# A change to a kernel

A Trainium2 kernel in raw Bass. Each change is traced through the code before it is run; then its result is given, and at the end why.

## The inputs

From the reference program:

~~~python
D_MODEL = 1024
BATCH = 1
SEQ = 512
DEPTH = 1
MIX_WIDTH = D_MODEL
NSA_WIDTH = MIX_WIDTH // 2
NSA_HEAD_DIM = 64
NSA_HEADS = NSA_WIDTH // NSA_HEAD_DIM
NSA_KV_HEADS = 2
NSA_GROUP = NSA_HEADS // NSA_KV_HEADS
NSA_KV_WIDTH = NSA_KV_HEADS * NSA_HEAD_DIM
CMP_STRIDE = 16
CMP_BLOCK = 2 * CMP_STRIDE
CMP_HIDDEN = 4 * NSA_HEAD_DIM
SEL_BLOCK = 64
N_SELECT = 16
WINDOW = 512
Q_BLOCK = 128
FORCED_SCORE = 1.0e4
MLSTM_WIDTH = MIX_WIDTH - NSA_WIDTH
MLSTM_HEADS = 4
MLSTM_V_DIM = MLSTM_WIDTH // MLSTM_HEADS
MLSTM_QK_DIM = MLSTM_V_DIM // 2
MLSTM_QK_WIDTH = MLSTM_HEADS * MLSTM_QK_DIM
MLSTM_CHUNK = 64
CONV_WIDTH = 4
REL_BUCKETS = 32
REL_MAX_DISTANCE = 128
MEM_TOKENS = 256
XATTN_HEADS = 4
XATTN_HEAD_DIM = D_MODEL // XATTN_HEADS
D_FF = -(-8 * D_MODEL // (3 * 256)) * 256
NORM_EPS = 1e-6
NEG_INF = -1.0e30
IN_WIDTH = sum(IN_SIZES)
IN_OFFSETS = tuple(int(o) for o in np.cumsum(IN_SIZES)[:-1])
DEPTH_2 = 2
N_A = DEPTH_2 // 2
N_B = DEPTH_2 - N_A
N_HEADS = 16
def setup_inputs(seed=0):
    out = dict(first_inputs(seed))
    for name, value in second_inputs(seed + 1).items():
        if name != "x":
            out[name + "_2"] = value
    return out
def setup_inputs(seed=0):
    import zlib
    import numpy as np
    out = dict(_drawn_inputs(seed))
    spreads = {}
    factors = {'cmp_pos_k': 8.0,
     'cmp_pos_v': 6.615,
     'conv_b': 5.522,
     'mlstm_norm': 3.57,
     'mix_norm_post': 3.404,
     'xattn_norm_pre': 4.263,
     'mem_norm': 2.747,
     'xattn_norm_post': 4.194,
     'ffn_norm_pre': 3.757,
     'ffn_norm_post': 5.925,
     'ffn1_norm_2': 8.0,
     'mix_norm_2': 8.0,
     'ffn2_norm_2': 8.0,
     'conv_b_pw1_2': 59.51,
     'conv_b_dw_2': 53.205,
     'conv_ln_g_2': 45.592,
     'conv_ln_b_2': 64.0,
     'conv_b_pw2_2': 61.584,
     'kv_norm_2': 26.468,
     'final_norm_2': 8.698}
    for name, (base, spread) in spreads.items():
        noise = np.random.default_rng([zlib.crc32(name.encode()), seed]).standard_normal(out[name].shape)
        drawn = base * np.exp(spread * noise) if base else spread * noise
        out[name] = __import__('jax').numpy.asarray(drawn.astype(out[name].dtype))
    for name, factor in factors.items():
        out[name] = (out[name] * factor).astype(out[name].dtype)
    return out
~~~

## The kernel

This version passes the check below. Parts that the changes do not touch are left out, as marked.

~~~python
import concourse.bass as bass
import numpy as np
from concourse import mybir
from contextlib import ExitStack
P = 128
D, S, MEM, DFF = 1024, 512, 256, 2816
HALF = 256
KC = D // P
FC = DFF // P
TB = S // P
DH = 64
NCMP = S // 16 - 1
GW = 2 * NCMP + 2
TAPS = 31
# ... lines 15 to 17 left out
NSA_ITEMS = [(half, qb, br) for half in range(2) for qb in range(TB) for br in range(3)]
# ... lines 19 to 21 left out
STICK = 2 * S + S // 2
UNIT = KC * P
RING = 4
DN_KS = [(0, 8), (8, 8), (16, 6)]
GT, MI, MF = 0, 32, 64
HBM_BIAS = P + S
STAGES = [("in", 24, 24), ("cmp", 8, 0), ("out", 8, 8), ("xkv", 16, 16), ("xq", 8, 8), ("xo", 8, 8),
          ("gu0", 44, 44), ("dn0", 24, 8), ("gu1", 44, 44), ("dn1", 24, 8), ("pw1", 16, 16),
# ... lines 30 to 40 stand in the diff
           ("final_norm", 8), ("b_pw1", 16), ("b_dw", 8), ("ln_g", 8), ("ln_b", 8), ("b_pw2", 8),
           ("w_dw", 8 * TAPS), ("conv_w", 16), ("conv_b", 4), ("mlstm_norm", 4), ("pos_k", 16),
           ("pos_v", 16)]
CONSTS = [("ident", P), ("ones", P), ("minus_ones", P), ("mask_from_query", P), ("minus_from_here", P), ("not_after", P),
          ("pick", 4 * P), ("to_row", 16), ("has_block", 1), ("one", 1), ("zero", 1), ("norm_eps", 1), ("ln_eps", 1)]
def starts(sizes):
    found, at = {}, 0
    for name, size, *_ in sizes:
        found[name], at = at, at + size
    return found, at
U0, UNITS = starts(STAGES)
B0, _ = starts([(n, b) for n, _, b in STAGES])
# ... lines 53 to 62 stand in the diff
    for i in range(min(peel, n)):
        yield i
    if n > peel:
        with eng.Fori(peel, n) as i:
            yield i
class Steps:
    def __init__(self, eng, sem):
        self.eng, self.sem, self.base, self.n = eng, sem, 0, 0
    def done(self, instruction):
        self.eng.wait_ge(self.sem, self.mark(instruction))
# ... lines 73 to 76 left out
    def loop(self, n, per, peel=0):
        first = self.base + self.n
# ... lines 79 to 82 left out
        self.base, self.n = first + n * per, 0
def block_program(nc, t, out):
    f32, f32r = mybir.dt.float32, mybir.dt.float32r
    ALU, ACT, AX = mybir.AluOpType, mybir.ActivationFunctionType, mybir.AxisListType
    mult, add, sub, amax, amin = ALU.mult, ALU.add, ALU.subtract, ALU.max, ALU.min
    ctx = ExitStack()
    with ctx:
# ... lines 90 to 92 left out
        def sem(name):
            return ctx.enter_context(nc.semaphore(name))
        def dram(name, shape):
            return nc.dram_tensor(name, shape, f32).ap()
        w_raw, w_hi, w_lo = sb("w_raw", RING * UNIT), sb("w_hi", RING * UNIT, f32r), sb("w_lo", RING * UNIT, f32r)
        x = sb("x", KC * S)
        vec, cst = sb("vec", NVEC), sb("cst", NCST)
        rB = sb("rB", S)
        sq, acc = sb("sq", 2 * S), sb("acc", S)
        t0, t1 = sb("t0", S), sb("t1", S)
# ... lines 103 to 105 left out
        h_hi, h_lo = sb("h_hi", KC * S, f32r), sb("h_lo", KC * S, f32r)
# ... lines 107 to 155 left out
        bank = [banks[i // 4][:, (i % 4) * S:(i % 4 + 1) * S] for i in range(8)]
        bias_dram, qkv_dram = dram("bias_by_distance", (8, HBM_BIAS)), dram("stick_qkv", (KC, P, 3, S))
        raw_in = [sem(f"raw_in{i}") for i in range(RING)]
        w_hi_made, w_lo_made = sem("w_hi_made"), sem("w_lo_made")
        w_used = sem("w_used")
        evacuated = sem("evacuated")
        op_hi, op_lo = sem("op_hi"), sem("op_lo")
        f_hi, f_lo = sem("f_hi"), sem("f_lo")
        squared, summed = sem("squared"), sem("summed")
        stat_done, root_done, r_done = sem("stat_done"), sem("root_done"), sem("r_done")
# ... lines 166 to 171 stand in the diff
        rel_in, bias_psum, bias_sb, bias_out, toep_in = (sem(n) for n in ("rel_in", "bias_psum", "bias_sb", "bias_out", "toep_in"))
        v_ready, v_turned, v_stored = sem("v_ready"), sem("v_turned"), sem("v_stored")
        conv_in, gates_in, gates_turned, gates_out = (sem(n) for n in ("conv_in", "gates_in", "gates_turned", "gates_out"))
        gathered, hid_done, hid_bias, hid_act, cmp_proj, cmp_out = (sem(n) for n in ("gathered", "hid_done", "hid_bias", "hid_act", "cmp_proj", "cmp_out"))
        n_q, n_qk, n_add, n_exp, n_scaled, n_turned, n_pT, n_pv = (sem("nsa_" + n) for n in ("q", "qk", "add", "exp", "scaled", "turned", "pT", "pv"))
        m_row, m_col, m_colout, m_bc, m_floor, m_qk, m_diag, m_decay, m_weight, m_pv, m_h, m_sq, m_sum, m_root = (
            sem("ml_" + n) for n in ("row", "col", "colout", "bc", "floor", "qk", "diag", "decay", "weight", "pv", "h", "sq", "sum", "root"))
        m_soft, m_inv, m_factor, n_seen = sem("ml_soft"), sem("ml_inv"), sem("ml_factor"), sem("nsa_seen")
        x_qk, x_max, x_exp, x_scaled, x_turned, x_pT, x_pv = (sem("x_" + n) for n in ("qk", "max", "exp", "scaled", "turned", "pT", "pv"))
        c_glu, c_diag, c_pe, c_taps, c_product_made, c_product_used, c_conv, c_cent, c_norm = (
            sem("c_" + n) for n in ("glu", "diag", "pe", "taps", "product_made", "product_used", "conv", "cent", "norm"))
# ... lines 183 to 185 left out
        gb_in, bias_fill, pad_done, gather_part, gates_part, m_abs = (sem(n) for n in ("gb_in", "bias_fill", "pad_done", "gather_part", "gates_part", "ml_abs"))
        def cut(tile, k, w=S):
            return tile[:, bass.ds(k * w, w)]
        def col(name, c=0):
            return vec[:, bass.ds(c + VEC[name], 1)]
        def const(name, rows=P, lo=0, hi=None):
            size = dict(CONSTS)[name]
            return cst[0:rows, CST[name] + lo:CST[name] + (size if hi is None else hi)]
        ident = const("ident")
        ml_rows = [sq[0:4, 0:S], rB[0:4, :], sq[0:4, S:2 * S], acc[0:4, :], t0[0:4, :], t1[0:4, :]]
        def taps_done(pair, i, s):
# ... lines 197 to 202 stand in the diff
            def load_x(i):
                sp.dma_start(cut(x, i, 2 * S), t["x"][:, 2 * i:2 * i + 2].rearrange("p c n -> p (c n)")).then_inc(x_in[i], 16)
            load_x(0)
            sp.dma_start(vec[:], t["vectors"]).then_inc(vec_in, 16)
            load_x(1)
            def load(slot, src, q):
                u = 4 * q + slot
                if not (isinstance(q, int) and u < RING):
                    sp.wait_ge(w_lo_made, u - 3)
                width = src.shape[-1]
                sp.dma_start(w_raw[:, slot * UNIT:slot * UNIT + width], src).then_inc(raw_in[slot], 16)
            def flat(w):
                return w.rearrange("u p k n -> u p (k n)")
            def stage(name, w):
                w = flat(w)
                q0 = U0[name] // RING
                for it in rounds(sp, w.shape[0] // RING):
                    for j in range(RING):
                        load(j, w[bass.ds(RING * it + j, 1)].rearrange("u p n -> (u p) n"), q0 + it)
# ... lines 222 to 273 left out
        def _(pe):
# ... lines 275 to 279 left out
            def unit(q, j, dst, ks, hi, lo, start, stop, n=S, made=None, wait=op_lo):
                slot, q = j % RING, q + j // RING
                pe.wait_ge(w_lo_made, 4 * q + slot + 1)
                for i, k in enumerate(ks):
                    if made is not None:
                        pe.wait_ge(wait, made + k + 1)
                    at = slot * UNIT + i * P
                    parts = ((w_hi, hi), (w_lo, hi), (w_hi, lo))
                    for m, (w, o) in enumerate(parts):
                        last = columns_by_half(dst, w[:, at:at + P], o, k * n, n, start and i == 0 and m == 0,
                                               stop and i == len(ks) - 1 and m == 2)
                last.then_inc(w_used, 1)
            def bank_free(b):
                if not (isinstance(b, int) and b < 4):
                    pe.wait_ge(evacuated, b - 3)
            def feature_sum(name, n=S):
                pe.wait_ge(summed, SUM0[name] + 9)
                nc.tensor.matmul(bank[7][:, 0:n], const("ones"), acc[:, 0:n], start=True, stop=True).then_inc(stat_done, 1)
            def dense(name, hi, lo, operand, norm=None, n=S):
                for it in rounds(pe, stage_blocks[name] // 4, peel=1):
                    for j in range(4):
                        bank_free(B0[name] + 4 * it + j)
                        first = isinstance(it, int) and it == 0 and j == 0
                        unit(U0[name] // 4 + it, j, bank[j], range(KC), hi, lo, True, True, n,
# ... lines 304 to 309 stand in the diff
                        b, r = divmod(j, 3)
                        k0, kn = DN_KS[r]
                        if r == 0:
                            bank_free(B0[name] + 4 * it + b)
                        first = isinstance(it, int) and it == 0 and b == 0
                        unit(U0[name] // 4 + 3 * it, j, bank[b], range(k0, k0 + kn), a_hi, a_lo, r == 0, r == 2,
                             made=FC * f if first else None, wait=f_lo)
# ... lines 317 to 321 left out
            for b in range(22):
# ... lines 323 to 326 left out
                if b - 1 in V_IN:
# ... lines 328 to 332 left out
                    src = (t0, t1)[idx % 2]
# ... lines 334 to 438 left out
                nc.tensor.matmul(bank[6 + hd % 2][:, kb * P:S], const("ones"), src, start=kb == 0,
                                 stop=kb == 3).then_inc(m_pv, 1)
# ... lines 441 to 512 left out
            for s in range(16 + 2):
# ... lines 514 to 522 left out
                if r >= 0:
# ... lines 524 to 531 left out
                    if qb == 3:
                        pe.wait_ge(x_pT, r + 1)
                        for dv in range(2):
                            c = 2 * hd + dv
                            if c >= 2:
                                pe.wait_ge(op_lo, R0["xo"] + c - 1)
                            for k in range(2):
                                last = nc.tensor.matmul(bank[4 + dv][:], vx[:, k * D + c * P:k * D + (c + 1) * P],
# ... lines 540 to 551 stand in the diff
                if j % 2 == 0:
                    pe.wait_ge(c_glu, c + 1)
                    pe.wait_ge(c_diag, c + 1)
                    if not (isinstance(pair, int) and pair == 0):
# ... lines 556 to 561 left out
            for it in rounds(pe, KC // 2, peel=2):
                first = isinstance(it, int) and it == 0
                for j in range(4):
                    bank_free(B0["pw1"] + 4 * it + j)
                    unit(U0["pw1"] // 4 + it, j, bank[j], range(KC), h_hi, h_lo, True, True,
                         made=R0["pw1"] if first and j == 0 else None)
# ... lines 568 to 576 left out
                last = nc.tensor.matmul(bank[7][:], const("ones"), cut(cv, c), start=c == 0, stop=c == KC - 1)
# ... lines 578 to 658 left out
        def _(act):
            steps = Steps(act, act_step)
            def split(name, it, per, j):
                q, slot = U0[name] // RING + it * (per // RING) + j // RING, j % RING
                if isinstance(q, int) and 4 * q + slot >= UNITS:
                    return
                act.wait_ge(raw_in[slot], 16 * (q + 1))
                if not (isinstance(q, int) and q == 0):
                    act.wait_ge(w_used, 4 * q + slot - 3)
                nc.scalar.activation(cut(w_hi, slot, UNIT), cut(w_raw, slot, UNIT), ACT.Copy).then_inc(w_hi_made, 1)
            def chunk(norm, c, k, gain, src=x, hi=h_hi, n=S):
                if not (isinstance(c, int) and c == 0 and NORM[norm] == 0):
                    act.wait_ge(summed, SUM0[norm] + c)
                nc.scalar.activation(sq[:, (k % 2) * S:(k % 2) * S + n], cut(src, c, n), ACT.Square).then_inc(squared, 1)
                if gain is not None:
                    nc.scalar.activation(cut(hi, c, n), cut(src, c, n), ACT.Copy, scale=col(gain, c)).then_inc(op_hi, 1)
# ... lines 675 to 690 stand in the diff
                        act.wait_ge(evacuated, B0[name] + 4 * it + j)
# ... lines 692 to 698 stand in the diff
                        c = 4 * it + j // 3
# ... lines 700 to 709 stand in the diff
                chunk("mix", c, c, "mix_norm_pre")
                if c % 4 == 3:
                    split("in", 0, 4, c // 4)
            act.wait_ge(cst_in, 16)
            for u in range(24):
                split("in", 0, 4, u + 2)
                if u == 0:
                    root("mix")
# ... lines 718 to 817 left out
            for s in range(16 + 2):
# ... lines 819 to 825 left out
                if r >= 0:
                    hd, qb = divmod(r, TB)
# ... lines 828 to 830 left out
                    for k in range(2):
                        at = ((hd % 2) * 2 + k) * S + qb * P
                        last = nc.scalar.activation(pxT[:, at:at + P], bank[2 + r % 2][:, k * P:(k + 1) * P], ACT.Copy)
                    last.then_inc(x_pT, 1)
                    if qb == 3:
# ... lines 836 to 852 stand in the diff
                    s, i = divmod(n, TAPS_POOL)
                    c, k = 2 * pair + s, TAPS_PE + i
                    at = 2 * TAPS_POOL * pair + n
                    if i == 0:
                        act.wait_ge(c_glu, c + 1)
                    if not (isinstance(pair, int) and pair == 0 and n < 2):
                        act.wait_ge(c_product_used, at - 1)
                    nc.scalar.activation(cut(c_product, n % 2), u_conv[:, bass.ds(c * (S + PAD) + k, S)], ACT.Identity,
                                         scale=col("w_dw", c * TAPS + k),
                                         bias=col("b_dw", c) if i == 0 else const("zero")).then_inc(c_product_made, 1)
            def diagonals(c, slot):
# ... lines 864 to 869 left out
            def glu(it, j):
                first = isinstance(it, int) and it == 0
# ... lines 872 to 962 left out
        def _(dve):
            steps = Steps(dve, dve_step)
            V = nc.vector
            def split(name, it, per, j):
                q, slot = U0[name] // RING + it * (per // RING) + j // RING, j % RING
                if isinstance(q, int) and 4 * q + slot >= UNITS:
                    return
                dve.wait_ge(w_hi_made, 4 * q + slot + 1)
                V.tensor_tensor(cut(w_lo, slot, UNIT), cut(w_raw, slot, UNIT), cut(w_hi, slot, UNIT).bitcast(f32), sub).then_inc(w_lo_made, 1)
            def lo_part(operand, c, gain, src=x, hi=h_hi, lo=h_lo, n=S):
                dve.wait_ge(op_hi, R0[operand] + c + 1)
                hi_c = cut(hi, c, n).bitcast(f32)
                if gain is None:
                    V.tensor_tensor(cut(lo, c, n), cut(src, c, n), hi_c, sub).then_inc(op_lo, 1)
                else:
                    V.scalar_tensor_tensor(cut(lo, c, n), cut(src, c, n), col(gain, c), hi_c, mult, sub).then_inc(op_lo, 1)
            def factor(name, dst=rB, n=S):
                dve.wait_ge(root_done, NORM[name] + 1)
                return V.reciprocal(dst[:, 0:n], dst[:, 0:n])
            def scaled(dst, src, r=None, by=None):
                r = rB[:] if r is None else r
# ... lines 984 to 1015 stand in the diff
                        c = 4 * it + j // 3
                        V.scalar_tensor_tensor(cut(x, c), bank[j // 3][:], by, cut(x, c), mult, add).then_inc(evacuated, 1)
                        if gain is None:
                            return
                        lo_part(operand, c, gain)
                stage(name, None, result, per=12, peel=2 if name == "dn4" else 0)
            def post_chunk(c, yb, gain):
# ... lines 1023 to 1035 stand in the diff
                dve.wait_ge(v_turned, i + 1)
                V.tensor_copy(dst, bank[5 + par][:, 0:n].rearrange("p (b f) -> p b f", f=P)).then_inc(v_stored, 1)
            V.memset(r_bias[:, 0:P], NEG).then_inc(bias_fill, 1)
            dve.wait_ge(vec_in, 16)
            for c in range(KC):
                dve.wait_ge(x_in[c // 2], 16)
                lo_part("mix", c, "mix_norm_pre")
                if c % 4 == 3:
                    split("in", 0, 4, c // 4)
# ... lines 1045 to 1053 left out
            for b in range(22):
# ... lines 1055 to 1057 left out
                src = bank[b % 4][:]
# ... lines 1059 to 1275 left out
            for s in range(16 + 1):
# ... lines 1277 to 1280 left out
                if r >= 0:
                    dve.wait_ge(x_exp, r + 1)
                    inv = small[:, 16 + r % 2:17 + r % 2]
                    steps.done(V.reciprocal(inv, small[:, 12 + r % 2:13 + r % 2]))
                    V.tensor_scalar(cut(px, r % 3, MEM), cut(px, r % 3, MEM), inv, None, mult).then_inc(x_scaled, 1)
                if s >= 6 and s % 4 == 2 or s == 16:
                    heads = [(s - 6) // 4] if s < 16 else [3]
                    for hd in heads:
                        for dv in range(2):
# ... lines 1290 to 1306 stand in the diff
                for i in range(i0, i1):
                    for s in range(2):
                        c = 2 * pair + s
                        cv_c = cut(cv, c)
# ... lines 1311 to 1315 left out
                        if i == TAPS_DVE:
                            dve.wait_ge(c_pe, c + 1)
                            done = V.tensor_tensor(cv_c, cv_c, bank[4 + s][:], add)
                        else:
                            u, w = u_conv[:, bass.ds(c * (S + PAD) + k, S)], col("w_dw", c * TAPS + k)
                            if i == 0:
                                done = V.tensor_scalar(cv_c, u, w, None, mult)
                            else:
                                done = V.scalar_tensor_tensor(cv_c, u, w, cv_c, mult, add)
# ... lines 1325 to 1413 left out
        def _(pool):
            G = nc.gpsimd
# ... lines 1416 to 1418 left out
            def sum_chunks(name, n=S):
                base = SUM0[name]
                if NORM[name]:
                    pool.wait_ge(stat_done, NORM[name])
                G.memset(acc[:, 0:n], 0.0).then_inc(summed, 1)
                for c in range(KC):
# ... lines 1425 to 1430 stand in the diff
            pool.dma_start(bias_dram, r_bias[0:8, :]).then_inc(bias_out, 16)
            pool.wait_ge(bias_out, 16)
            pool.dma_start(toep[:].rearrange("p (h n) -> p h n", n=S),
                           bass.AP(tensor=bias_dram.tensor, offset=1, ap=[[1, P], [HBM_BIAS, 8], [1, S]])).then_inc(toep_in, 16)
            pool.wait_ge(op_lo, R0["ml"] + 4)
            pool.dma_start(mem[:], t["mem"].rearrange("p c n -> p (c n)")).then_inc(mem_in, 16)
# ... lines 1437 to 1446 stand in the diff
                    acc_c = cut(c_acc, c % 2)
                    for i in range(1, TAPS_POOL):
                        n = c * TAPS_POOL + i
                        if i > 1:
                            pool.wait_ge(c_product_used, n)
                        elif pair:
                            pool.wait_ge(c_conv, c - 1)
                        pool.wait_ge(c_product_made, n + 1)
                        G.tensor_tensor(acc_c, cut(c_product, (n - 1) % 2) if i == 1 else acc_c, cut(c_product, n % 2),
                                        add).then_inc(c_product_used, 2 if i == 1 else 1)
# ... lines 1457 to 1490 left out
    made = {
        "ident": np.eye(P, dtype=np.float32), "ones": one, "minus_ones": -one,
        "mask_from_query": (r[None, :] >= r[:, None]) * np.float32(-1e30),
        "minus_from_here": -(r[:, None] >= r[None, :]).astype(np.float32),
        "not_after": np.where(r[:, None] > r[None, :], np.float32(NEG), np.float32(0)),
        "to_row": np.repeat(np.eye(4, dtype=np.float32).reshape(1, 16), P, axis=0),
# ... lines 1497 to 1513 left out
    nq, kc, vc, ks, vs, kw, vw, gt, mq, mk, mv, mi, mf, mo = parts
# ... lines 1515 to 1521 left out
    half = lambda m: np.split(m, 2, axis=1)
# ... lines 1523 to 1554 left out
~~~

## The check

Each version is built for the chip and then run in the instruction-level simulator with its race detector on. The run must end, and the outputs must be finite and agree with the reference within bounds. A version can fail by a data race, a semaphore race, a deadlock, NaN or inf, wrong values, a read of memory that it has not written, or a refusal by the build. The simulator fills memory that was never written with NaN and refuses most reads of bytes that still belong to an earlier tile.

## Change 1, to the kernel above

~~~diff
--- before.py
+++ after.py
@@ -30,11 +30,26 @@
           ("pw2", 8, 8), ("gu2", 44, 44), ("dn2", 24, 8), ("kv", 16, 16), ("gu3", 44, 44),
           ("dn3", 24, 8), ("q", 8, 8), ("o", 8, 8), ("gu4", 44, 44), ("dn4", 24, 8)]
 OPERANDS = [("mix", 8), ("cmp", 2), ("nsa", 4), ("ml", 4), ("mem", 8), ("xq", 8), ("xo", 8),
-            ("gu0", 8), ("gu1", 8), ("pw1", 8), ("pw2", 8), ("gu2", 8), ("kv", 8), ("gu3", 8),
+            ("gu0", 16), ("gu1", 16), ("pw1", 8), ("pw2", 8), ("gu2", 8), ("kv", 8), ("gu3", 8),
             ("q", 8), ("o", 8), ("gu4", 8)]
-NORMS = [("mix", 1), ("mem", 1), ("post_mix", 1), ("xq", 1), ("post_x", 1), ("gu0", 1),
-         ("post_ffn", 1), ("gu1", 1), ("pw1", 1), ("ln_mean", 0), ("ln_var", 1), ("gu2", 1),
-         ("kv", 1), ("q", 1), ("gu4", 1), ("final", 1)]
+SQUARES = {"post_x": [("y", None, c) for c in range(4)] + [("y", 0, c) for c in range(4, 8)]
+           + [("y", 1, 4), ("y", 1, 5), ("x", 0, 0), ("y", 1, 6), ("x", 0, 1), ("y", 1, 7), ("x", 0, 2), ("x", 0, 3)]
+           + [("x", 1, p) for p in range(4)],
+           "post_ffn": [("y", None, c) for c in range(7)] + [("y", 0, 7), ("x", 0, 0), ("y", 1, 7)]
+           + [("x", 0, p) for p in range(1, 4)] + [("x", 1, p) for p in range(4)]}
+def square_counts(items):
+    found, squares, sums, ends = {}, 0, 1, []
+    for i, (kind, half, at) in enumerate(items):
+        n = 1 if kind == "y" else 2
+        sums += n + (kind == "x" and at == 0)
+        squares += n
+        ends.append(sums)
+        found[(kind, half, at)] = (i % 2, squares, sums, ends[i - 2] if i >= 2 else 0)
+    return found, squares, sums
+COUNTS = {n: square_counts(items) for n, items in SQUARES.items()}
+NORMS = [("mix", 8, 9, 1), ("mem", 8, 9, 1), ("post_mix", 8, 9, 1), ("xq", 8, 9, 1), ("post_x", *COUNTS["post_x"][1:], 2),
+         ("gu0", 0, 0, 2), ("post_ffn", *COUNTS["post_ffn"][1:], 2), ("gu1", 0, 0, 2), ("pw1", 8, 9, 1), ("ln_mean", 0, 0, 1),
+         ("ln_var", 8, 9, 1), ("gu2", 8, 9, 1), ("kv", 8, 9, 1), ("q", 8, 9, 1), ("gu4", 8, 9, 1), ("final", 8, 9, 1)]
 VECTORS = [("mix_norm_pre", 8), ("mix_norm_post", 8), ("xattn_norm_pre", 8), ("mem_norm", 8),
            ("xattn_norm_post", 8), ("ffn_norm_pre", 8), ("ffn_norm_post", 8), ("ffn1_0", 8),
            ("ffn1_1", 8), ("mix_0", 8), ("mix_1", 8), ("ffn2_0", 8), ("ffn2_1", 8), ("kv_norm", 8),
@@ -53,10 +68,10 @@
 UEND = {n: U0[n] + k for n, k, _ in STAGES}
 BEND = {n: B0[n] + b for n, _, b in STAGES}
 R0, _ = starts(OPERANDS)
-SQ0, _ = starts([(n, 8 * sq) for n, sq in NORMS])
+SQ0, _ = starts([(n, sq) for n, sq, _, _ in NORMS])
 ACTED0, _ = starts([("gu0", FC), ("gu1", FC), ("pw1", KC), ("gu2", FC), ("gu3", FC), ("gu4", FC)])
-SUM0, _ = starts([(n, 9 * sq) for n, sq in NORMS])
-NORM = {n: i for i, (n, _) in enumerate(NORMS)}
+SUM0, _ = starts([(n, sums) for n, _, sums, _ in NORMS])
+NORM, _ = starts([(n, stats) for n, _, _, stats in NORMS])
 VEC, NVEC = starts(VECTORS)
 CST, NCST = starts(CONSTS)
 def rounds(eng, n, peel=0):
@@ -166,6 +181,7 @@
         vec_in, cst_in, mem_in = sem("vec_in"), sem("cst_in"), sem("mem_in")
         x_in = [sem(f"x_in{i}") for i in range(4)]
         posted = sem("posted")
+        y_half, yb_late = sem("y_half"), sem("yb_late")
         acted, inner_made, acted_mix, m_out = (sem(n) for n in ("acted", "inner_made", "acted_mix", "ml_out"))
         dve_step, act_step, pe_step = sem("dve_step"), sem("act_step"), sem("pe_step")
         spilled, fetched = ([sem(f"{n}{i}") for i in range(2)] for n in ("spilled", "fetched"))
@@ -197,6 +213,16 @@
             return 2 * (pair * (TAPS_DVE + 1) + i) + s + 1
         stage_blocks = {n: b for n, _, b in STAGES}
         V_IN = [8, 9, 10, 11, 12, 13]
+        def tokens(half, n=HALF):
+            return slice(half * n, half * n + n)
+        def pair_of(tile, p, half):
+            return tile[:, 2 * p * S:(2 * p + 2) * S].rearrange("p (c n) -> p c n", n=S)[:, :, tokens(half)]
+        def half_of(tile, c, half):
+            return tile[:, c * S + half * HALF:c * S + (half + 1) * HALF]
+        def both(tile):
+            return tile.rearrange("p (c n) -> p c n", n=HALF)
+        def gu_bank(it, j):
+            return (4, 5, 6, 3)[j] if isinstance(it, int) and it == 1 else j
         block = ctx.enter_context(nc.Block())
         @block.sync
         def _(sp):
@@ -304,6 +330,81 @@
                              made=R0[operand] if first else None)
                         if first and norm:
                             feature_sum(norm, n)
+            def half_unit(q, j, dst, ks, hi, lo, half, start, stop):
+                pe.wait_ge(w_lo_made, 4 * q + j + 1)
+                for i, k in enumerate(ks):
+                    at = j * UNIT + i * P
+                    for m, (w, o) in enumerate(((w_hi, hi), (w_lo, hi), (w_hi, lo))):
+                        last = nc.tensor.matmul(dst[:, 0:HALF], w[:, at:at + P], half_of(o, k, half), start=start and i == 0 and m == 0,
+                                                stop=stop and i == len(ks) - 1 and m == 2)
+                return last
+            def half_sum(post, kind, half, b):
+                last = [i for i in SQUARES[post] if i[:2] == (kind, half)][-1]
+                pe.wait_ge(summed, SUM0[post] + COUNTS[post][0][last][2])
+                nc.tensor.matmul(bank[b][:, 0:HALF], const("ones"), acc[:, tokens(half)], start=True, stop=True).then_inc(stat_done, 1)
+            def dense_then_halves(name, hi, lo, operand, post):
+                for j in range(4):
+                    bank_free(B0[name] + j)
+                    unit(U0[name] // 4, j, bank[j], range(KC), hi, lo, True, True, made=R0[operand] if j == 0 else None)
+                for half in range(2):
+                    for j in range(4):
+                        if half == 0:
+                            bank_free(B0[name] + 4 + j)
+                        last = half_unit(U0[name] // 4 + 1, j, bank[4 * half + j], range(KC), hi, lo, half, True, True)
+                        last.then_inc((y_half, w_used)[half], 1)
+                        if half == 1 and j == 0:
+                            half_sum(post, "y", 0, 0)
+            def dense_after_post(name, hi, lo, operand, post):
+                q = U0[name] // 4
+                for half in range(2):
+                    for k in range(KC):
+                        pe.wait_ge(op_lo, R0[operand] + KC * half + k + 1)
+                        for j in range(4):
+                            if half == 0 and k == 0:
+                                bank_free(B0[name] + j)
+                                pe.wait_ge(w_lo_made, 4 * q + j + 1)
+                            at = j * UNIT + k * P
+                            for m, (w, o) in enumerate(((w_hi, hi), (w_lo, hi), (w_hi, lo))):
+                                last = nc.tensor.matmul(bank[j][:, tokens(half)], w[:, at:at + P], half_of(o, k, half),
+                                                        start=half == 0 and k == 0 and m == 0, stop=k == KC - 1 and m == 2,
+                                                        skip_group_check=True)
+                            if half == 1 and k == KC - 1:
+                                last.then_inc(w_used, 1)
+                        if half == 0 and k == 1:
+                            half_sum(post, "y", 1, 4)
+                        if half == 1 and k == 3:
+                            half_sum(post, "x", 0, 7)
+                half_sum(post, "x", 1, 6)
+                for it in rounds(pe, stage_blocks[name] // 4, peel=2):
+                    if isinstance(it, int) and it == 0:
+                        continue
+                    for j in range(4):
+                        b = B0[name] + 4 * it + j
+                        second = isinstance(it, int)
+                        if not second or j == 3:
+                            bank_free(b)
+                        if second and j == 2:
+                            pe.wait_ge(root_done, NORM[name] + 2)
+                        unit(q + it, j, bank[gu_bank(it, j)], range(KC), hi, lo, True, True)
+            def down_then_halves(name, f, post):
+                for it in range(KC // 4):
+                    for j in range(12 if it == 0 else 9):
+                        b, r = divmod(j, 3)
+                        k0, kn = DN_KS[r]
+                        if r == 0:
+                            bank_free(B0[name] + 4 * it + b)
+                        unit(U0[name] // 4 + 3 * it, j, bank[b], range(k0, k0 + kn), a_hi, a_lo, r == 0, r == 2,
+                             made=FC * f if it == 0 and b == 0 else None, wait=f_lo)
+                bank_free(B0[name] + 7)
+                for half in range(2):
+                    for r, (k0, kn) in enumerate(DN_KS):
+                        last = half_unit(U0[name] // 4 + 5, 1 + r, bank[3 + half], range(k0, k0 + kn), a_hi, a_lo, half, r == 0, r == 2)
+                        if half:
+                            last.then_inc(w_used, 1)
+                        elif r == 2:
+                            last.then_inc(y_half, 1)
+                        if half == 1 and r == 0:
+                            half_sum(post, "y", 0, 0)
             def down(name, f):
                 for it in rounds(pe, KC // 4, peel=1):
                     for j in range(12):
@@ -540,12 +641,10 @@
                                                         pxT[:, ((hd % 2) * 2 + k) * S:((hd % 2) * 2 + k + 1) * S],
                                                         start=k == 0, stop=k == 1)
                             last.then_inc(x_pv, 1)
-            dense("xo", h_hi, h_lo, "xo")
-            feature_sum("post_x")
-            dense("gu0", h_hi, h_lo, "gu0", "gu0")
-            down("dn0", 0)
-            feature_sum("post_ffn")
-            dense("gu1", h_hi, h_lo, "gu1", "gu1")
+            dense_then_halves("xo", h_hi, h_lo, "xo", "post_x")
+            dense_after_post("gu0", h_hi, h_lo, "gu0", "post_x")
+            down_then_halves("dn0", 0, "post_ffn")
+            dense_after_post("gu1", h_hi, h_lo, "gu1", "post_ffn")
             down("dn1", 1)
             def taps(pair, j):
                 i, c = j // 2, 2 * pair + j // 2
@@ -675,16 +774,17 @@
             def root(name, dst=rB, n=S, eps="norm_eps"):
                 act.wait_ge(stat_done, NORM[name] + 1)
                 nc.scalar.activation(dst[:, 0:n], bank[7][:, 0:n], ACT.Sqrt, scale=1.0 / D, bias=const(eps)).then_inc(root_done, 1)
-            def stage(name, norm=None, after=None, per=4, peel=0):
+            def stage(name, norm=None, after=None, per=4, peel=0, posted_first=False):
                 n_it = (UEND[name] - U0[name]) // per
                 for it in rounds(act, n_it, peel=max(peel, 1 if norm else 0)):
                     for j in range(per):
-                        split(name, it, per, j + 2)
-                        if isinstance(it, int) and it == 0 and j == 0 and norm:
+                        if not (posted_first and isinstance(it, int) and it == 0):
+                            split(name, it, per, j + 2)
+                        if isinstance(it, int) and it == 0 and j == 0 and norm and not posted_first:
                             root(norm)
                         if after:
                             after(it, j)
-            def gate_up(name, f, norm):
+            def gate_up(name, f, norm, posted_first=False):
                 def inner(it, j):
                     if j % 2:
                         c = 2 * it + j // 2
@@ -692,7 +792,7 @@
                         nc.scalar.activation(t0[:], t0[:], ACT.Silu).then_inc(acted, 1)
                         act.wait_ge(inner_made, FC * f + c + 1)
                         nc.scalar.activation(cut(a_hi, c), t1[:], ACT.Copy).then_inc(f_hi, 1)
-                stage(name, norm, inner)
+                stage(name, norm, inner, posted_first=posted_first)
             def down(name, norm, gain, src=x):
                 def result(it, j):
                     if j % 3 == 2:
@@ -700,10 +800,24 @@
                         act.wait_ge(evacuated, B0[name] + c + 1)
                         chunk(norm, c, j // 3, gain, src)
                 stage(name, None, result, per=12, peel=2 if name == "dn4" else 0)
-            def post(norm, base, gain):
-                for c in range(KC):
-                    act.wait_ge(posted, base + c + 1)
-                    chunk(norm, c, c, gain)
+            def post_tile(norm, src, dst, gain, c, half=None):
+                n, at = (S, 0) if half is None else (HALF, half * HALF)
+                slot, _, _, free = COUNTS[norm][0][("y", half, c)]
+                act.wait_ge(summed, SUM0[norm] + free)
+                nc.scalar.activation(sq[:, slot * S:slot * S + n], src[:, 0:n], ACT.Square).then_inc(squared, 1)
+                nc.scalar.activation(dst[:, c * S + at:c * S + at + n], src[:, 0:n], ACT.Copy,
+                                     scale=col(gain, c)).then_inc(yb_late if half else evacuated, 1)
+            def half_root(name, half, b):
+                act.wait_ge(stat_done, NORM[name] + half + 1)
+                nc.scalar.activation(rB[:, tokens(half)], bank[b][:, 0:HALF], ACT.Sqrt, scale=1.0 / D,
+                                     bias=const("norm_eps")).then_inc(root_done, 1)
+            def operand_pair(post, base, gain, half, p):
+                act.wait_ge(posted, base + 4 * half + p + 1)
+                slot, _, _, free = COUNTS[post][0][("x", half, p)]
+                act.wait_ge(summed, SUM0[post] + free)
+                nc.scalar.activation(both(cut(sq, slot)), pair_of(x, p, half), ACT.Square).then_inc(squared, 2)
+                for c in (2 * p, 2 * p + 1):
+                    nc.scalar.activation(half_of(h_hi, c, half), half_of(x, c, half), ACT.Copy, scale=col(gain, c)).then_inc(op_hi, 1)
             act.wait_ge(vec_in, 16)
             for c in range(KC):
                 act.wait_ge(x_in[c // 2], 16)
@@ -836,17 +950,58 @@
                         for dv in range(2):
                             act.wait_ge(x_pv, 2 * hd + dv + 1)
                             nc.scalar.activation(cut(h_hi, 2 * hd + dv), bank[4 + dv][:], ACT.Copy).then_inc(op_hi, 1)
-            def result_yb(it, j):
-                act.wait_ge(evacuated, B0["xo"] + 4 * it + j + 1)
-                chunk("post_x", 4 * it + j, j, None, yb_x)
-            stage("xo", None, result_yb)
-            root("post_x")
-            post("gu0", 8, "ffn_norm_pre")
-            gate_up("gu0", 0, "gu0")
-            down("dn0", "post_ffn", None, yb_h)
-            root("post_ffn")
-            post("gu1", 16, "ffn1_0")
-            gate_up("gu1", 1, "gu1")
+            for j in range(4):
+                split("xo", 0, 4, j + 2)
+                act.wait_ge(w_used, U0["xo"] + j + 1)
+                post_tile("post_x", bank[j], yb_x, "xattn_norm_post", j)
+            for j in range(2):
+                split("xo", 1, 4, j + 2)
+            for j in range(4):
+                act.wait_ge(y_half, j + 1)
+                post_tile("post_x", bank[j], yb_x, "xattn_norm_post", 4 + j, 0)
+            half_root("post_x", 0, 0)
+            for j in range(4):
+                split("gu0", 0, 4, j)
+                act.wait_ge(w_used, U0["xo"] + 4 + j + 1)
+                post_tile("post_x", bank[4 + j], yb_x, "xattn_norm_post", 4 + j, 1)
+                if j:
+                    operand_pair("post_x", 8, "ffn_norm_pre", 0, j - 1)
+            half_root("post_x", 1, 4)
+            operand_pair("post_x", 8, "ffn_norm_pre", 0, 3)
+            def second_half(name, post, base, gain):
+                for p in range(4):
+                    operand_pair(post, base, gain, 1, p)
+                    if p == 1:
+                        half_root(name, 0, 7)
+                for j in (4, 5):
+                    split(name, 0, 4, j)
+                half_root(name, 1, 6)
+            second_half("gu0", "post_x", 8, "ffn_norm_pre")
+            gate_up("gu0", 0, "gu0", posted_first=True)
+            for it in range(2):
+                for j in range(12):
+                    if 12 * it + j + 2 < 24:
+                        split("dn0", it, 12, j + 2)
+                    c = 4 * it + j // 3
+                    if j % 3 == 2 and c < 7:
+                        act.wait_ge(w_used, U0["dn0"] + 3 * c + 3)
+                        post_tile("post_ffn", bank[c % 4], yb_h, "ffn_norm_post", c)
+            act.wait_ge(y_half, 5)
+            post_tile("post_ffn", bank[3], yb_h, "ffn_norm_post", 7, 0)
+            split("gu1", 0, 4, 0)
+            half_root("post_ffn", 0, 0)
+            split("gu1", 0, 4, 1)
+            operand_pair("post_ffn", 16, "ffn1_0", 0, 0)
+            split("gu1", 0, 4, 2)
+            act.wait_ge(w_used, UEND["dn0"])
+            post_tile("post_ffn", bank[4], yb_h, "ffn_norm_post", 7, 1)
+            split("gu1", 0, 4, 3)
+            operand_pair("post_ffn", 16, "ffn1_0", 0, 1)
+            half_root("post_ffn", 1, 4)
+            operand_pair("post_ffn", 16, "ffn1_0", 0, 2)
+            operand_pair("post_ffn", 16, "ffn1_0", 0, 3)
+            second_half("gu1", "post_ffn", 16, "ffn1_0")
+            gate_up("gu1", 1, "gu1", posted_first=True)
             down("dn1", "pw1", "mix_0")
             def products(pair, n0, n1):
                 for n in range(n0, n1):
@@ -984,32 +1139,33 @@
                 if by is None:
                     return V.tensor_tensor(dst, src, r, mult)
                 return V.scalar_tensor_tensor(dst, src, by, r, mult, mult)
-            def stage(name, norm, result, per=4, peel=0, count=0):
+            def stage(name, norm, result, per=4, peel=0, count=0, posted_first=False):
                 n_it = (UEND[name] - U0[name]) // per
-                peel = max(peel, 1 if norm else 0)
-                if norm:
+                peel = max(peel, 2 if posted_first else 1 if norm else 0)
+                if norm and not posted_first:
                     split(name, 0, per, 2)
                     steps.done(factor(norm))
                 for it in steps.loop(n_it, count, peel):
                     for j in range(per):
-                        if not (norm and isinstance(it, int) and it == 0 and j == 0):
+                        if not (norm and isinstance(it, int) and it == 0 and (j == 0 or posted_first)):
                             split(name, it, per, j + 2)
                         dve.wait_ge(w_used, U0[name] + per * it + j + 1)
                         result(it, j)
-            def gate_up(name, f, norm):
+            def gate_up(name, f, norm, posted_first=False):
                 def inner(it, j):
                     c = 2 * it + j // 2
                     b = B0[name] + 4 * it + j
+                    src = bank[gu_bank(it, j) if posted_first else j]
                     if j % 2 and not (isinstance(c, int) and FC * f + c == 0):
                         dve.wait_ge(f_lo, FC * f + c)
-                    scaled((t0, t1)[j % 2][:], bank[j][:]).then_inc(evacuated, 1)
+                    scaled((t0, t1)[j % 2][:], src[:]).then_inc(evacuated, 1)
                     if j % 2:
                         dve.wait_ge(acted, ACTED0[name] + c + 1)
                         dve.wait_ge(evacuated, b + 1)
                         V.tensor_tensor(t1[:], t0[:], t1[:], mult).then_inc(inner_made, 1)
                         dve.wait_ge(f_hi, FC * f + c + 1)
                         V.tensor_tensor(cut(a_lo, c), t1[:], cut(a_hi, c).bitcast(f32), sub).then_inc(f_lo, 1)
-                stage(name, norm, inner)
+                stage(name, norm, inner, posted_first=posted_first)
             def down(name, operand, gain, by=0.5):
                 def result(it, j):
                     if j % 3 == 2:
@@ -1023,13 +1179,37 @@
                 dst = (t0, t1)[c % 2]
                 steps.done(V.scalar_tensor_tensor(dst[:], cut(yb, c), col(gain, c), rB[:], mult, mult))
                 V.tensor_tensor(cut(x, c), cut(x, c), dst[:], add).then_inc(posted, 1)
-            def post(norm, yb, gain, operand, gain_next):
-                steps.done(factor(norm))
-                for c in range(KC + 1):
-                    if c < KC:
-                        post_chunk(c, yb, gain)
-                    if c:
-                        lo_part(operand, c - 1, gain_next)
+            def half_factor(name, half):
+                dve.wait_ge(root_done, NORM[name] + half + 1)
+                return V.reciprocal(rB[:, tokens(half)], rB[:, tokens(half)])
+            def post_pair(yb, made, half, p):
+                dve.wait_ge(*made(half, p))
+                dst = both((t0, t1)[p % 2][:])
+                r = rB[:, tokens(half)].unsqueeze(1).to_broadcast([P, 2, HALF])
+                steps.done(V.tensor_tensor(dst, pair_of(yb, p, half), r, mult))
+                V.tensor_tensor(pair_of(x, p, half), pair_of(x, p, half), dst, add).then_inc(posted, 1)
+            def lo_pair(operand, gain, half, p):
+                for c in (2 * p, 2 * p + 1):
+                    dve.wait_ge(op_hi, R0[operand] + KC * half + c + 1)
+                    V.scalar_tensor_tensor(half_of(h_lo, c, half), half_of(x, c, half), col(gain, c),
+                                           half_of(h_hi, c, half).bitcast(f32), mult, sub).then_inc(op_lo, 1)
+            def post_halves(norm, yb, made, name, gain, first):
+                steps.done(half_factor(norm, 0))
+                for p in range(4):
+                    post_pair(yb, made, 0, p)
+                    if p >= first:
+                        split(name, 0, 4, p)
+                    lo_pair(name, gain, 0, p)
+                steps.done(half_factor(norm, 1))
+                for p in range(4):
+                    post_pair(yb, made, 1, p)
+                    if p:
+                        lo_pair(name, gain, 1, p - 1)
+                lo_pair(name, gain, 1, 3)
+                split(name, 0, 4, 4)
+                steps.done(half_factor(name, 0))
+                split(name, 0, 4, 5)
+                steps.done(half_factor(name, 1))
             def backwards(half):
                 return toep_st[:, half * S:(half + 1) * S][:, ::-1]
             def turn_in(i, par, dst, n):
@@ -1290,17 +1470,23 @@
                             c = 2 * hd + dv
                             dve.wait_ge(op_hi, R0["xo"] + c + 1)
                             V.tensor_tensor(cut(h_lo, c), bank[4 + dv][:], cut(h_hi, c).bitcast(f32), sub).then_inc(op_lo, 1)
-            def xo_out(it, j):
-                V.tensor_copy(cut(yb_x, 4 * it + j), bank[j][:]).then_inc(evacuated, 1)
-            stage("xo", None, xo_out)
-            post("post_x", yb_x, "xattn_norm_post", "gu0", "ffn_norm_pre")
-            gate_up("gu0", 0, "gu0")
-            def dn0_out(it, j):
-                if j % 3 == 2:
-                    V.tensor_copy(cut(yb_h, 4 * it + j // 3), bank[j // 3][:]).then_inc(evacuated, 1)
-            stage("dn0", None, dn0_out, per=12)
-            post("post_ffn", yb_h, "ffn_norm_post", "gu1", "ffn1_0")
-            gate_up("gu1", 1, "gu1")
+            for u in range(2, 8):
+                split("xo", 0, 4, u)
+            def xo_made(half, p):
+                if half == 0 or p < 2:
+                    return evacuated, B0["xo"] + 2 * p + 2
+                return yb_late, 2 * p - 2
+            post_halves("post_x", yb_x, xo_made, "gu0", "ffn_norm_pre", 0)
+            gate_up("gu0", 0, "gu0", posted_first=True)
+            for u in range(2, 24):
+                split("dn0", 0, 12, u)
+            def dn0_made(half, p):
+                if half == 0 or p < 3:
+                    return evacuated, B0["dn0"] + 2 * p + 2
+                return yb_late, 5
+            split("gu1", 0, 4, 0)
+            post_halves("post_ffn", yb_h, dn0_made, "gu1", "ffn1_0", 1)
+            gate_up("gu1", 1, "gu1", posted_first=True)
             down("dn1", "pw1", "mix_0")
             V.memset(u_conv[:].rearrange("p (c n) -> p c n", n=S + PAD)[:, :, 0:PAD], 0.0).then_inc(pad_done, 1)
             def taps(pair, i0, i1):
@@ -1425,6 +1611,22 @@
                     pool.wait_ge(squared, SQ0[name] + c + 1)
                     pool.wait_ge(summed, base + c + 1)
                     G.tensor_tensor(acc[:, 0:n], acc[:, 0:n], sq[:, (c % 2) * S:(c % 2) * S + n], add).then_inc(summed, 1)
+            def sum_post(post):
+                pool.wait_ge(stat_done, NORM[post])
+                G.memset(acc[:], 0.0).then_inc(summed, 1)
+                for kind, half, at in SQUARES[post]:
+                    slot, squares, sums, _ = COUNTS[post][0][(kind, half, at)]
+                    n = 1 if kind == "y" else 2
+                    cols = slice(0, S) if half is None else tokens(half)
+                    before = SUM0[post] + sums - n
+                    if kind == "x" and at == 0:
+                        pool.wait_ge(stat_done, NORM[post] + half + 1)
+                        G.memset(acc[:, cols], 0.0).then_inc(summed, 1)
+                    pool.wait_ge(squared, SQ0[post] + squares)
+                    for i in range(n):
+                        src = sq[:, slot * S + i * HALF:slot * S + i * HALF + cols.stop - cols.start]
+                        pool.wait_ge(summed, before + i)
+                        G.tensor_tensor(acc[:, cols], acc[:, cols], src, add).then_inc(summed, 1)
             sum_chunks("mix")
             pool.wait_ge(bias_sb, 1)
             pool.wait_ge(bias_fill, 1)
@@ -1437,10 +1639,8 @@
             sum_chunks("mem", MEM)
             sum_chunks("post_mix")
             sum_chunks("xq")
-            sum_chunks("post_x")
-            sum_chunks("gu0")
-            sum_chunks("post_ffn")
-            sum_chunks("gu1")
+            sum_post("post_x")
+            sum_post("post_ffn")
             sum_chunks("pw1")
             for pair in range(KC // 2):
                 for c in (2 * pair, 2 * pair + 1):
~~~

### Trace

1. Hunks in diff order.
 - Tables: OPERANDS gives gu0 and gu1 16 increments each. SQUARES/COUNTS set the order, the `sq` slots and the `summed` counts. NORMS carries squares, sums and stats.
 - SQ0, SUM0 and NORM are rebuilt from those.
 - Semaphores `y_half` and `yb_late` are added.
 - Helpers `tokens`, `pair_of`, `half_of`, `both`, `gu_bank` are added.
 - PE: `half_unit`, `half_sum`, `dense_then_halves`, `dense_after_post`, `down_then_halves`, on banks 0-7, with `w_used`, `y_half`, `stat_done`.
 - PE calls: xo, gu0, dn0 and gu1 use them.
 - ACT: `stage`/`gate_up` get `posted_first`; `post_tile`, `half_root`, `operand_pair` and a straight-line schedule replace `post`.
 - DVE: `posted_first`, `half_factor`, `post_pair`, `lo_pair`, `post_halves`, and bare splits for xo and dn0.
 - Pool: `sum_post` on `acc` halves.

2. Count tables. For post_x there are 20 items: 12 "y" (one square each) and 8 "x" (two each), so 28 squares. Sums are 1 + 28 + 2 = 31, the 2 being the memsets at x,0,0 and x,1,0. Running sums: y,0,7 at 9; y,1,4 at 10; y,1,5 at 11; x,0,0 at 14; y,1,6 at 15; x,0,1 at 17; y,1,7 at 18; x,0,2 at 20; x,0,3 at 22; x,1,3 at 31. Pool's loop produces the same: memset, then n adds, each inc 1. For post_ffn there are 9 "y" and 8 "x": 25 squares, 28 sums. Does ACT issue squares in table order? For post_x: y 0-3, y,0,4-7, y14, y15, x00, y16, x01, y17, x02, x03, x1p. It matches. For post_ffn: y 0-6, y07, x00, y17, x01, x02, x03, x1p. It matches too.

3. Stats numbering. NORM starts: mix 0, mem 1, post_mix 2, xq 3, post_x 4, gu0 6, post_ffn 8, gu1 10, pw1 12. PE sums come in order y0, y1, x0, x1, giving 5, 6, 7, 8. `half_root("post_x", 0/1)` waits 5, 6 and `half_root("gu0", 0/1)` waits 7, 8. `sum_post("post_ffn")` waits 8 before clearing `acc`. These agree.

4. Evacuation. `yb_late if half else evacuated` sends half None and 0 to `evacuated`: 8 for xo, 7 + 1 for dn0, which equals the block counts. `yb_late` gets 4, then 1; `dn0_made` waits 5. `y_half` gets 4, then 1; ACT waits 5. `posted` gains 8 per post, matching bases 8 and 16.

5. PSUM. Can gu0 half 1, written with `start=half == 0 and k == 0 and m == 0`, add onto stale data in columns 256-511? By the Trainium skill's PSUM page, the first flagged matmul clears the bits of the whole 2 KiB bank, so the first unflagged write to those columns overwrites. Bank 0 receives the y0 sum only after `summed` 9, which follows ACT's reads of bank 0. In iteration 1, bank 6 is guarded by `pe.wait_ge(root_done, NORM[name] + 2)` and bank 3 by `bank_free(b)`. Banks 4 and 5 were read before the operands of half 1 existed. No overlap is found.

6. Weight slots at xo to gu0. ACT: `split("gu0", 0, 4, j)` for j = 0..3, with y1(4+j) and x0(j-1) between, then `half_root("post_x", 1, 4)`, then x03. DVE in `post_halves` with first=0: post 0, split 0, lo 0; post 1, split 1, lo 1; post 2, split 2, lo 2; post 3, split 3, lo 3. PE at half 0, k 0 waits `w_lo_made` for all four units, and only after k = 1 issues `half_sum(post, "y", 1, 4)`. Can this lock? Unit 3's low part comes after lo 2, which needs `op_hi` of x02. ACT issues x02 at j = 3, ahead of `half_root(…, 1, 4)`. DVE therefore reaches split 3, PE passes k 0 and k 1, the y1 sum is made and ACT proceeds. This one closes.

7. Second half at gu0. `half_root("gu0", 0, 7)` comes after x11. PE's x0 sum comes after half 1 k = 3, needing lo(1,0) and lo(1,1), whose `op_hi` is x10 and x11, already issued. Splits 4 and 5 need `w_used` from k = 7, which needs x13, issued before them. This closes.

8. dn0. PE covers units 0-11, 12-20, then 21-23 by `half_unit` with q = U0/4 + 5, j = 1, 2, 3. `w_used` totals 24. The half-1 r = 0 matmul is followed by the y0 sum, whose square y07 waits `y_half` 5. ACT then runs `split("gu1",0,4,0)`, `half_root(…,0,0)`, split 1, x00, split 2, y17, split 3, x01. Each `w_used` wait is met by PE finishing units 20-23. PE then enters `dense_after_post("gu1", …)`.

9. The same question as in step 6, at gu1. ACT's lines are, in order:
`operand_pair("post_ffn", 16, "ffn1_0", 0, 1)`
`half_root("post_ffn", 1, 4)`
`operand_pair("post_ffn", 16, "ffn1_0", 0, 2)`.
Here x02 stands after the root, unlike in step 6.
 - ACT at `half_root` waits `stat_done` ≥ 8 + 2 = 10. At this point it is 9 (the y0 sum).
 - The tenth increment is PE's `half_sum(post, "y", 1, 4)`, placed under `if half == 0 and k == 1`, after the k = 0 loop.
 - In the k = 0 loop at j = 3 PE waits `w_lo_made` ≥ 4q + 4, which is U0[gu1] + 4.
 - DVE has done split 0 before `post_halves`. With first = 1 it does post 0, lo 0; post 1, split 1, lo 1; post 2, split 2, lo 2; then post 3, split 3. Before lo 2, `w_lo_made` is U0[gu1] + 3.
 - lo 2 is `lo_pair("gu1", gain, 0, 2)` with c = 4: `dve.wait_ge(op_hi, R0[operand] + KC * half + c + 1)` is R0[gu1] + 5. x00 and x01 have given 4 increments, so `op_hi` is R0[gu1] + 4.
 - The fifth increment is in x02, behind ACT's `half_root`.

10. Can another path break the ring? The only increments to `w_lo_made` are in DVE's `split`; split 3 for gu1 occurs only at p = 3, since `stage` with `posted_first` skips iteration 0. `op_hi` for gu1 comes only from `operand_pair`. Is an excess left over from gu0? gu0 made 16 `op_hi` and 16 are booked in OPERANDS, so no. Is an excess left in `stat_done`? Eight were made by the end of gu0's operand, as step 3 counts. Is PE able to reach k = 1 sooner? The `w_lo_made` wait stands at k = 0 for every j, and matmuls on PE are issued in program order. The ring is ACT waits PE, PE waits DVE, DVE waits ACT.

11. Remaining places. Pool sits at x,0,2 waiting for `squared`, and SP waits `w_lo_made` for later loads, so neither frees it. `rB` halves are rewritten only after `posted` proves the products done. No race is found earlier.

12. Weighing. The counts, banks and gu0 schedule close. The wait ring at the start of gu1 is met on every schedule, because all three parties follow fixed queue orders. The forecast is that the run reaches the second post-norm hand-over and stops there with ACT, PE and DVE waiting on each other.

Verdict before the run: it deadlocks (chance of passing: 4 in 100).

### Result

The version deadlocked.

~~~text
DeadlockException: Deadlock detected!
simulate(): machine quiescent with 49 timeline(s) still parked — deadlock:
  core 0 I-17063: parked on SemWait { wait: SyncWait { sync_type: semaphore, id: 114, ant_name: Some("stat_done"), wait_mode: sem_ge_imm, wait_value: Some(10), wait_reg: None }, receive_overhead_ns: 8 }
  core 0 I-21054: parked on SemWait { wait: SyncWait { sync_type: semaphore, id: 108, ant_name: Some("op_hi"), wait_mode: sem_ge_imm, wait_value: Some(63), wait_reg: None }, receive_overhead_ns: 7 }
  core 0 I-23952: parked on SemWait { wait: SyncWait { sync_type: semaphore, id: 112, ant_name: Some("squared"), wait_mode: sem_ge_imm, wait_value: Some(75), wait_reg: None }, receive_overhead_ns: 8 }
[cut]
~~~

## Trying a fix

Step 9 found this ring. ACT's wait is `stat_done` 10; DVE's `op_hi` 63 is 58 + 5; Pool's `squared` 75 is 60 + 15, the pair x02. The message is cut before PE. The repair must issue x02 ahead of `half_root("post_ffn", 1, 4)`, as gu0 already does.

~~~diff
--- before.py
+++ after.py
@@ -998,6 +998,6 @@
             split("gu1", 0, 4, 3)
             operand_pair("post_ffn", 16, "ffn1_0", 0, 1)
+            operand_pair("post_ffn", 16, "ffn1_0", 0, 2)
             half_root("post_ffn", 1, 4)
-            operand_pair("post_ffn", 16, "ffn1_0", 0, 2)
             operand_pair("post_ffn", 16, "ffn1_0", 0, 3)
             second_half("gu1", "post_ffn", 16, "ffn1_0")
~~~

With x02 first, its `posted` 19 needs only lo 1, whose operands are out. DVE then passes lo 2 and split 3, PE reaches k = 1 and the y1 sum raises `stat_done` to 10. The order of squares and all counts stay, since the root makes no square. The second half repeats gu0's schedule, which the run has passed. A race or a count fault later in gu1 or dn1, hidden so far, is the remaining risk. Chance of passing: 85 in 100.

The patched version passed the check.

The run confirms that the order breaks the ring at gu1 and that no second fault lay behind it in the checked run; a chip run was not made. The word "must" before the patch was too strong: by the code, `split` of unit 3 placed ahead of lo 2 on DVE would break the same ring (not run). The patch cures the fault and keeps the halves. On ACT, `half_root("post_ffn", 1, 4)` now stands behind the square and two copies of pair 2. The printed gu0 schedule already has this order, so no other place needs mending.

## Why change 1 failed

The rule comes from the code: the increment that a wait needs must not depend on work standing behind that wait on its own queue. Before the change, `feature_sum("post_ffn")` stood ahead of `dense("gu1", ...)` on PE, so ACT's root needed no gu1 weight unit.

A chip would likely hang too (not run): the debugging page of the Trainium skill names an unsatisfiable set of semaphore waits as a cause of hangs.

The trace in hindsight. The forecast was right. Step 9 decided it, and step 10 closed the ring by excluding other sources of the increments. The deadlock's waits stand at the gu1 values, so the gu0 hand-over passes and step 6's contrast holds. Step 10's claim that only `split` increments `w_lo_made` rests partly on left-out lines, which the result bears out. Step 11's reason for `rB` is too broad: at `half_root("post_ffn", 0, 0)` the last readers are gu0's `scaled` products, which `posted` does not count; the order comes from `f_lo`, for which the dn0 units wait. The trace named no second fault, and the patched version showed none.

To carry over. When a change reorders waits and the work that feeds them on several in-order queues, follow each wait to its producer and check that nothing the producer needs, directly or through a third engine's weight splits, stands behind that wait on its own queue. Repeat this at every call site, since gu0 passes where gu1 locks with a different order on ACT; `first` leaves split 3 behind lo 2 at both.
